# Two-layer hybrid transformer step: gated FFNs, RWKV, retention and forgetting attention

A Trainium2 kernel in raw Bass, and a series of changes to it. Each change is traced through the code, then its result is given.

A `Fori` over `DEPTH` = 2 layers runs two gated FFNs, a mixer of RWKV, retention and forgetting attention, and a gated per-layer projection on 256 prompt and 32 sample columns held feature-major in `xT`. The sync queue streams weights into the `RING` of `wc` slots and the `wd` slots. The pool queue loads states and caches, stores the mixer's results and loads `p_in`. The tensor engine writes eight PSUM banks, and the scalar and vector engines evacuate them and do the pointwise work, with mixer scratch laid over the same `arena` that serves the FFNs. Explicit semaphores order the queues against each other: those in `layer_sems` are cleared by the barrier that ends each layer, while `mixin`, `zstore`, `sh_out` and `p_in` keep counting and are waited on with a `layer` term.

## The inputs

The reference program's inputs, by name, type and shape:

~~~text
x_prompt: float32 [1, 256, 1024]
x_sample: float32 [1, 32, 1024]
cache_fox_k: float32 [2, 1, 512, 8, 64]
cache_fox_v: float32 [2, 1, 512, 8, 64]
cache_fox_logf: float32 [2, 1, 512, 8]
state_rwkv: float32 [2, 1, 4, 64, 64]
state_rwkv_shift: float32 [2, 1, 1, 864]
state_ret: float32 [2, 1, 4, 64, 64]
p_prompt: float32 [2, 1, 256, 256]
p_sample: float32 [2, 1, 32, 256]
norm_ffn1: float32 [2, 1024]
w_ffn1_gate: float32 [2, 1024, 2816]
w_ffn1_up: float32 [2, 1024, 2816]
w_ffn1_down: float32 [2, 2816, 1024]
norm_mix: float32 [2, 1024]
w_in: float32 [2, 1024, 3944]
fox_forget_bias: float32 [2, 8]
rwkv_mu: float32 [2, 864]
rwkv_w0: float32 [2, 256]
rwkv_w_up: float32 [2, 32, 256]
rwkv_a0: float32 [2, 256]
rwkv_a_up: float32 [2, 32, 256]
rwkv_g_up: float32 [2, 32, 256]
rwkv_k_k: float32 [2, 256]
rwkv_k_a: float32 [2, 256]
rwkv_r_k: float32 [2, 4, 64]
rwkv_ln_w: float32 [2, 256]
rwkv_ln_b: float32 [2, 256]
w_out: float32 [2, 1024, 1024]
norm_ffn2: float32 [2, 1024]
w_ffn2_gate: float32 [2, 1024, 2816]
w_ffn2_up: float32 [2, 1024, 2816]
w_ffn2_down: float32 [2, 2816, 1024]
w_ple_proj: float32 [2, 256, 1024]
ple_norm: float32 [2, 1024]
w_ple_gate: float32 [2, 1024, 1024]
norm_final: float32 [1024]
~~~

## The kernel

This version passes the check below. Parts that the changes do not touch are left out, as marked.

~~~python
from contextlib import ExitStack
import numpy as np
import concourse.bass as bass
from concourse import mybir
F32 = mybir.dt.float32
ALU = mybir.AluOpType
ACT = mybir.ActivationFunctionType
AX_X = mybir.AxisListType.X
P = 128
DEPTH, D, DFF = 2, 1024, 2816
TP, TS = 256, 32
T = TP + TS
PAST = 512
DB = D // P
FB = DFF // P
HD = 64
FOX_H = 8
EPS = 1e-6
RWKV_EPS = 64e-5
RET_EPS = 1e-6
RING = 4
SLOT = DB * 256
N_FFN_SLOTS = FB
N_Z_SLOTS = 16
POS_FFN = (0, N_FFN_SLOTS + N_Z_SLOTS + 4)
POS_Z = N_FFN_SLOTS
POS_OUT = POS_Z + N_Z_SLOTS
POS_PROJ = POS_FFN[1] + N_FFN_SLOTS
POS_GATE = POS_PROJ + 1
N_SLOTS = POS_GATE + 4
DSTEPS = FB // 2
N_DOWN = 4 * DSTEPS
Z_SMALL, Z_R, Z_K, Z_V = 0, 1, 3, 5
Z_TQ, Z_TK, Z_TV, Z_TG = 7, 9, 11, 13
Z_FQ, Z_FK, Z_FV, Z_FG = 15, 19, 23, 27
NZ = 31
N_SHIFTED = 7
TILES = ((0, 128), (128, 128), (256, 32))
CH = 32
NCH = T // CH
CONSTS = {}
# ... lines 42 to 49 left out
N_CONST = _at
C_EPS, C_ONE, C_REPS, C_TEPS, C_KKB, C_SMALLSC, C_SMALLM, C_SMALLA = range(8)
PARAMS = {}
# ... lines 53 to 57 left out
N_PARAM = _at
MIXIN_PER_LAYER, ZSTORE_PER_LAYER, SH_OUT_PER_LAYER, P_IN_PER_LAYER = 16 * 10, 16 * 13, 16, 16
KK_SCALE = float(2.0 ** 30)
LOG_DECAY = -float(np.exp(-0.5))
def head_of(g):
    return 64 * (g // 2), g % 2
def program(nc, wcol, wdown, x_in, p_in, consts_in, params_in, foxl_in, kc_in, vc_in, clf_in, srwkv_in, sret_in,
            nf_in, y_out, k_out, v_out, logf_out, shift_out, rwkv_out, ret_out):
    with ExitStack() as ctx:
        def sb(name, *shape):
            return ctx.enter_context(nc.sbuf_tensor(name, list(shape), F32))
# ... lines 69 to 79 left out
        ARENA = FB * T + DSTEPS * 1024
# ... lines 81 to 83 left out
        EXTRA = 4480
        extra = sb("extra", P, EXTRA)
        et = sb("et", P, 2, T)
        class Space:
            def __init__(self, t, size):
                self.t, self.size, self.at = t, size, 0
            def take(self, *shape):
                n = int(np.prod(shape))
                v = self.t[:, self.at:self.at + n]
# ... lines 93 to 99 left out
        A = Space(arena, ARENA)
# ... lines 101 to 116 left out
        X = Space(extra, EXTRA)
        tok = X.take(3, 8, 128)
        st = X.take(11, 2, HD)
        M = Space(dz.rearrange("p a b -> p (a b)"), N_SHIFTED * T)
# ... lines 121 to 123 left out
        M = Space(arena, ARENA)
# ... lines 125 to 133 left out
        R = Space(arena, ARENA)
# ... lines 135 to 143 left out
        F = Space(arena, ARENA)
# ... lines 145 to 161 left out
        bank = [ctx.enter_context(nc.psum_tensor(f"bank{i}", [P, 512], F32)) for i in range(8)]
        def c(name, rows=slice(0, P)):
            a, n = CONSTS[name]
            return con[rows, a:a + n]
        def col(i, rows=slice(0, P)):
            a = CONSTS["cols"][0] + i
            return con[rows, a:a + 1]
        def pa(name, i=0, rows=slice(0, P)):
            a = PARAMS[name][0] + i
            return par[rows, a:a + 1]
        names = ["col0", "col1", "col2", "col3", "col_used"] + [f"down{j}" for j in range(DSTEPS)] + """
            down_used down_ps x_ready sq norm_ps ln rstd h gate_ps up_ps exp_ps silu hidden z_ps z_ev
            par_in negp vchain schain sh_cp out_ps
            small e_small lowin low_ps e_low gcp ccs kraw ksq kk_ps kln rn bonin bon_ps bon_ok
            lcs dexc dend exps prods tr_ps trc mats_ps masks lev y_ps ycp d_ps lvl bv_ps bvc ua_ps uac
            u_ps u_ok s_ps s_ok o_ps o_ok gn_ps gn_sq gn_ln gn_rs gn_done
            rotsrc rot_ps rotd rtr_ps rtrc sm_ps smd kv_ps rsd ro_ps ro_ok rgate
            fu_ok fe_ok fl_ok lgf_ok fc_ok fmask vt_ps vtc fs_ps fmx fexp fpn ft_ps ftc fo_ps fo_ok fg_e fg_ok
            ss_ps smk smx sexp spn st_ps stc so_ps so_ok kcnew
            mixout pj_ps pj_cp pj_sq g_ps g_max g_exp g_t""".split()
        sems = {n: ctx.enter_context(nc.semaphore(n)) for n in names}
        S = sems
        numbers = [s.num for s in sems.values()]
        layer_sems = range(min(numbers), max(numbers) + 1)
        assert len(layer_sems) == len(names)
        for n in ("mixin", "zstore", "sh_out", "p_in"):
            S[n] = ctx.enter_context(nc.semaphore(n))
        start_sem = ctx.enter_context(nc.semaphore("start"))
        clear_sem = ctx.enter_context(nc.semaphore("zeroed"))
        end_sem = {n: ctx.enter_context(nc.semaphore("end_" + n)) for n in ("sq", "ps", "ln", "rs", "y", "st")}
        with nc.Block() as block:
            @block.sync
            def _(sp):
                sp.dma_start(xT[:], x_in).then_inc(start_sem, 16)
                sp.dma_start(con[:], consts_in).then_inc(start_sem, 16)
                sp.dma_start(nf[:], nf_in).then_inc(start_sem, 16)
                sp.wait_ge(clear_sem, 2)
                sp.dma_start(foxL[32:40, :, :], foxl_in).then_inc(start_sem, 16)
                sp.wait_ge(start_sem, 64)
            @block.gpsimd
            def _(pool):
                pool.memset(foxL[:], 0.0).then_inc(clear_sem, 1)
                pool.memset(foxR[:], 0.0).then_inc(clear_sem, 1)
                pool.wait_ge(clear_sem, 2)
                pool.memset(foxR[0:8, :], 1.0).then_inc(clear_sem, 1)
            @block.scalar
            def _(act):
                act.preload_act_table_set("natural_log_exp_and_others")
        with nc.Fori(0, DEPTH) as layer:
            with nc.Block() as block:
                @block.sync
                def _(sp):
                    sp.dma_start(par[:], params_in[layer]).then_inc(S["par_in"], 16)
                    def load_cols(p0, n):
                        for p in range(p0, p0 + n):
                            if p >= RING:
                                sp.wait_ge(S["col_used"], p - RING + 1)
                            sp.dma_start(wc[:, p % RING, :], wcol[layer, p]).then_inc(S[f"col{p % RING}"], 16)
                    def load_down(f):
                        for j in range(2 * DSTEPS):
                            n = 2 * DSTEPS * f + j
                            if j >= DSTEPS:
                                sp.wait_ge(S["down_used"], n - DSTEPS + 1)
                            elif f:
                                sp.wait_ge(S["mixout"], 1)
                            sp.dma_start(wd[:, j % DSTEPS].rearrange("p k n -> p (k n)"), wdown[layer, n])\
                              .then_inc(S[f"down{j % DSTEPS}"], 16)
                    load_cols(POS_FFN[0], N_FFN_SLOTS)
                    load_down(0)
                    load_cols(POS_Z, N_Z_SLOTS + 4)
                    load_cols(POS_FFN[1], N_FFN_SLOTS)
                    load_down(1)
                    load_cols(POS_PROJ, 5)
                @block.gpsimd
                def _(pool):
                    pool.dma_start(st[:, 0, :, :], srwkv_in[layer, 0]).then_inc(S["mixin"], 16)
                    pool.dma_start(st[:, 9, :, :], srwkv_in[layer, 1]).then_inc(S["mixin"], 16)
                    pool.wait_ge(S["z_ev"], 8 + NZ)
                    for b in range(4):
                        pool.dma_start(k_out[layer, b], zT[:, Z_FK + b, :]).then_inc(S["zstore"], 16)
                        pool.dma_start(v_out[layer, b], zT[:, Z_FV + b, :]).then_inc(S["zstore"], 16)
                    pool.wait_ge(S["sh_cp"], 1)
                    pool.dma_start(shift_out[layer], shc[:]).then_inc(S["sh_out"], 16)
                    pool.wait_ge(S["s_ok"], 18)
                    pool.dma_start(rwkv_out[layer, 0], st[:, 8, :, :]).then_inc(S["zstore"], 16)
                    pool.dma_start(rwkv_out[layer, 1], st[:, 10, :, :]).then_inc(S["zstore"], 16)
                    pool.wait_ge(S["gn_done"], 1)
                    pool.dma_start(rst[:, 0, :, :], sret_in[layer, 0]).then_inc(S["mixin"], 16)
                    pool.dma_start(rst[:, 5, :, :], sret_in[layer, 1]).then_inc(S["mixin"], 16)
                    pool.wait_ge(S["rsd"], 10)
                    pool.dma_start(ret_out[layer, 0], rst[:, 4, :, :]).then_inc(S["zstore"], 16)
                    pool.dma_start(ret_out[layer, 1], rst[:, 6, :, :]).then_inc(S["zstore"], 16)
                    pool.wait_ge(S["zstore"], layer * ZSTORE_PER_LAYER + 16 * 12)
                    pool.wait_ge(S["gn_done"], 2)
                    for b in range(4):
                        pool.dma_start(kc[:, b, 0:PAST], kc_in[layer, b]).then_inc(S["mixin"], 16)
                    pool.dma_start(vc[:], vc_in[layer]).then_inc(S["mixin"], 16)
                    pool.dma_start(clf[0:8, :], clf_in[layer]).then_inc(S["mixin"], 16)
                    pool.wait_ge(S["lgf_ok"], 1)
                    pool.dma_start(logf_out[layer], lgf[0:8, :]).then_inc(S["zstore"], 16)
                    pool.wait_ge(S["zstore"], layer * ZSTORE_PER_LAYER + 16 * 13)
                    pool.wait_ge(S["sh_out"], layer * SH_OUT_PER_LAYER + 16)
                    pool.wait_ge(S["x_ready"], 24)
                    pool.nop().then_inc(S["mixout"], 1)
                    pool.dma_start(zT[:, 16:18, :], p_in[layer]).then_inc(S["p_in"], 16)
                    pool.wait_ge(S["p_in"], layer * P_IN_PER_LAYER + 16)
                @block.scalar
                def _(act):
                    n_chain = [0]
                    def link(ins):
                        n_chain[0] += 1
                        ins.then_inc(S["schain"], 1)
                        act.wait_ge(S["schain"], n_chain[0])
                    def norm(s):
                        for b in range(DB):
                            act.wait_ge(S["x_ready"], 8 * s + b + 1)
                            act.activation(squares[s][:, b, :], xT[:, b, :], ACT.Square).then_inc(S["sq"], 1)
                        act.wait_ge(S["norm_ps"], s + 1)
                        act.activation(rs[:], bank[0][:, 0:T], ACT.Ln, bias=col(C_EPS)).then_inc(S["ln"], 1)
                        act.wait_ge(S["ln"], s + 1)
                        act.activation(rs[:], rs[:], ACT.Exp, scale=-0.5).then_inc(S["rstd"], 1)
                    def ffn(f):
                        def chunk(n, q):
                            act.wait_ge(S["gate_ps"], n + (FB * f + 1))
                            act.wait_ge(S["hidden"], n + (FB * f + 3))
                            act.activation(et[:, q % 2, :], bank[2 * q][:, 0:T], ACT.Exp, scale=-1.0)\
                               .then_inc(S["exp_ps"], 1)
                        with act.Fori(0, FB // 4) as i:
                            for q in range(4):
                                chunk(i * 4 + q, q)
                        for q in range(FB % 4):
                            chunk(FB // 4 * 4 + q, q)
# ... lines 294 to 296 left out
                    def z_copy(n, q):
                        act.wait_ge(S["z_ps"], n + 1)
                        return act.activation(zT[:, n, :] if isinstance(n, int) else zT[:, bass.ds(n, 1), :],
                                              bank[q][:, 0:T], ACT.Copy).then_inc(S["z_ev"], 1)
                    with act.Fori(0, NZ // 8) as i:
# ... lines 302 to 305 left out
                    act.wait_ge(S["small"], N_SHIFTED)
                    act.activation(esm, zT[:, Z_SMALL, :], ACT.Exp, scale=col(C_SMALLSC)).then_inc(S["e_small"], 1)
                    act.wait_ge(S["negp"], 1)
                    for i in range(4):
# ... lines 310 to 323 left out
                    act.wait_ge(S["lcs"], 2)
                    act.activation(einc, lc, ACT.Exp).then_inc(S["exps"], 1)
                    act.activation(einv, lc, ACT.Exp, scale=-1.0).then_inc(S["exps"], 1)
                    act.wait_ge(S["dexc"], 1)
                    act.activation(eexc, eexc, ACT.Exp).then_inc(S["exps"], 1)
                    act.wait_ge(S["dend"], 1)
                    act.activation(eend, eend, ACT.Exp).then_inc(S["exps"], 1)
                    for j in range(3):
                        n = TILES[j][1]
# ... lines 333 to 351 left out
                    def head_norm(which, eps):
                        act.wait_ge(S["gn_sq"], 1 + 2 * which)
                        for b in range(2):
                            act.wait_ge(S["gn_ps"], 4 * which + 3 + b)
                            act.activation(rs2[which][:, b, :], bank[4 + b][:, 0:T], ACT.Ln, bias=eps)\
                               .then_inc(S["gn_ln"], 1)
                        act.wait_ge(S["gn_ln"], 2 * which + 2)
                        act.activation(rs2[which], rs2[which], ACT.Exp, scale=-0.5).then_inc(S["gn_rs"], 1)
                    rs2 = (einv, osq)
                    head_norm(0, col(C_REPS))
                    act.wait_ge(S["gn_done"], 1)
                    for j in range(3):
                        n = TILES[j][1]
                        act.wait_ge(S["rtr_ps"], j + 1)
                        act.activation(rtok[0:n, j, :], bank[6][0:n, :], ACT.Copy).then_inc(S["rtrc"], 1)
                    act.activation(rg, zT[:, Z_TG:Z_TG + 2, :], ACT.Exp, scale=-1.0).then_inc(S["rgate"], 1)
                    head_norm(1, col(C_TEPS))
                    act.wait_ge(S["gn_done"], 2)
                    act.wait_ge(S["fu_ok"], 1)
                    link(act.activation(fe[0:8, :], fe[0:8, :], ACT.Exp))
                    act.activation(fe[0:8, :], fe[0:8, :], ACT.Ln, bias=col(C_ONE, slice(0, 8))).then_inc(S["fl_ok"], 1)
                    act.activation(fg, zT[:, Z_FG:Z_FG + 4, :], ACT.Exp, scale=-1.0).then_inc(S["fg_e"], 1)
                    for j in range(3):
                        n = TILES[j][1]
                        act.wait_ge(S["vt_ps"], j + 1)
                        act.activation(vtok[0:n, j, :], bank[6 + j % 2][0:n, :], ACT.Copy).then_inc(S["vtc"], 1)
                    for h in range(FOX_H):
# ... lines 379 to 382 left out
                        act.activation(pq[:, h % 2, 0:128], sp_[:, 0:128], ACT.Exp, scale=0.125,
                                       bias=fm[:, 8 + 2 * (h % 2):9 + 2 * (h % 2)],
                                       accum_out=fm[:, 12 + 2 * (h % 2):13 + 2 * (h % 2)]).then_inc(S["fexp"], 1)
                        act.activation(pq[:, h % 2, 128:384], sp_[:, 128:384], ACT.Exp, scale=0.125,
                                       bias=fm[:, 9 + 2 * (h % 2):10 + 2 * (h % 2)],
                                       accum_out=fm[:, 13 + 2 * (h % 2):14 + 2 * (h % 2)]).then_inc(S["fexp"], 1)
# ... lines 389 to 392 left out
                    for g in range(2):
                        act.wait_ge(S["smx"], g + 1)
                        act.activation(ps_s[:, g, 0:PAST], bank[2 * g][:, :], ACT.Exp, scale=0.125,
                                       bias=fm[:, 20 + g:21 + g], accum_out=fm[:, 22 + g:23 + g]).then_inc(S["sexp"], 1)
                        act.activation(ps_s[:, g, PAST:], ps_s[:, g, PAST:], ACT.Exp, scale=0.125,
                                       bias=fm[:, 20 + g:21 + g], accum_out=fm[:, 24 + g:25 + g]).then_inc(S["sexp"], 1)
                        act.wait_ge(S["st_ps"], 2 * g + 1)
# ... lines 400 to 405 left out
                    for b in range(DB):
                        act.wait_ge(S["pj_ps"], b + 1)
                        act.activation(zT[:, b, :], bank[b % 4][:, 0:T], ACT.Copy).then_inc(S["pj_cp"], 1)
                        act.wait_ge(S["pj_cp"], b + 1)
                        act.activation(zT[:, 8 + b, :], zT[:, b, :], ACT.Square).then_inc(S["pj_sq"], 1)
                    act.wait_ge(S["norm_ps"], 4)
                    act.activation(rs[:], bank[7][:, 0:T], ACT.Ln, bias=col(C_EPS)).then_inc(S["ln"], 1)
                    act.wait_ge(S["ln"], 4)
                    act.activation(rs[:], rs[:], ACT.Exp, scale=-0.5).then_inc(S["rstd"], 1)
                    for b in range(DB):
                        act.wait_ge(S["g_max"], b + 1)
                        act.activation(zT[:, 18 + b, :], zT[:, 18 + b, :], ACT.Exp, scale=-1.0).then_inc(S["g_exp"], 1)
                @block.vector
                def _(dve):
                    n_chain = [0]
                    def link(ins):
                        n_chain[0] += 1
                        ins.then_inc(S["vchain"], 1)
                        dve.wait_ge(S["vchain"], n_chain[0])
                    def norm(s, gains):
                        dve.wait_ge(S["rstd"], s + 1)
                        dve.wait_ge(S["x_ready"], 8 * (s + 1))
                        for b in range(DB):
                            dve.scalar_tensor_tensor(hT[:, b, :], xT[:, b, :], pa(gains, b), rs[:],
                                                     ALU.mult, ALU.mult).then_inc(S["h"], 1)
                    def ffn(f):
                        def chunk(n, q):
# ... lines 433 to 443 left out
                            dve.tensor_tensor(dst, e, bank[2 * q + 1][:, 0:T], ALU.mult).then_inc(S["hidden"], 1)
                        with dve.Fori(0, FB // 4) as i:
                            for q in range(4):
                                chunk(i * 4 + q, q)
# ... lines 448 to 453 left out
                    def sigmoid_of(e):
                        link(dve.tensor_scalar(e, e, 1.0, None, ALU.add))
                        link(dve.reciprocal(e, e))
# ... lines 457 to 499 left out
                    for b in range(2):
                        dve.wait_ge(S["kk_ps"], b + 1)
                        dve.tensor_scalar(khat[:, b, :], bank[b][:, 0:T], 1e-24, None, ALU.max).then_inc(S["kln"], 1)
                    dve.wait_ge(S["rn"], 2)
                    link(dve.tensor_tensor(kkf, kkf, khat, ALU.mult))
# ... lines 505 to 525 left out
                        def four(x):
                            return x[rows, :, 0:n]
                        def half(bk):
                            return bk[rows, 0:256].rearrange("p (g t) -> p g t", g=2)[:, :, 0:n]
                        def mask(name, k, i=0):
                            m = c(name)[rows, i * 128:i * 128 + n]
                            return m.unsqueeze(1).to_broadcast([n, k, n])
# ... lines 533 to 581 left out
                    def head_norm(which, o, sq, rstd):
                        dve.wait_ge(S["o_ok"] if which == 0 else S["ro_ok"], 6)
                        for b in range(2):
                            dve.wait_ge(S["gn_ps"], 4 * which + 1 + b)
                            link(dve.tensor_tensor(o[:, b, :], o[:, b, :], bank[2 + b][:, 0:T], ALU.subtract))
                        dve.tensor_tensor(sq, o, o, ALU.mult).then_inc(S["gn_sq"], 2)
                        dve.wait_ge(S["gn_rs"], which + 1)
                        link(dve.tensor_tensor(o, o, rstd, ALU.mult))
# ... lines 590 to 598 left out
                    for b in range(4):
                        dve.wait_ge(S["rot_ps"], b + 1)
                        link(dve.tensor_tensor(rott[:, b, :], bank[b][:, 0:T], c("sin"), ALU.mult))
                    cos4 = c("cos").unsqueeze(1).to_broadcast([P, 4, T])
                    link(dve.tensor_tensor(qk, qk, cos4, ALU.mult))
                    link(dve.tensor_tensor(qk, qk, rott, ALU.add))
                    dq, ds_ = (c(x).rearrange("p (b t) -> p b t", b=2) for x in ("dquery", "dstate"))
                    link(dve.tensor_tensor(qdec, qk[:, 0:2, :], dq, ALU.mult))
                    dve.tensor_tensor(kdec, qk[:, 2:4, :], ds_, ALU.mult).then_inc(S["rotd"], 1)
                    for j in range(3):
                        n = TILES[j][1]
                        m = (c("retmask")[0:n, :] if j < 2 else c("retmask_s")[0:n, :]).rearrange("p (g t) -> p g t", g=4)
                        for e in range(2):
                            dve.wait_ge(S["sm_ps"], 2 * j + e + 1)
                            dve.tensor_tensor(smx[0:n, j, :].rearrange("p (g t) -> p g t", g=4)[:, 2 * e:2 * e + 2, 0:n],
                                              bank[e][0:n, 0:256].rearrange("p (g t) -> p g t", g=2)[:, :, 0:n],
                                              m[:, 2 * e:2 * e + 2, :], ALU.mult).then_inc(S["smd"], 1)
                    dve.wait_ge(S["mixin"], layer * MIXIN_PER_LAYER + 64)
                    dch = c("dchunk")
                    for i in range(5):
                        old, new = (i, i + 1) if i < 4 else (5, 6)
                        dve.wait_ge(S["kv_ps"], 5)
                        if 1 <= i < 4:
                            dve.wait_ge(S["rsd"], 2 * i)
                        for b in range(2):
                            s = 128 * (i // 2) + 64 * b
                            dve.scalar_tensor_tensor(rst[:, new, b, :], rst[:, old, b, :],
# ... lines 626 to 640 left out
                    dve.wait_ge(S["gn_done"], 2)
                    dve.wait_ge(S["zstore"], layer * ZSTORE_PER_LAYER + 16 * 12)
                    e8 = slice(0, 8)
                    link(dve.tensor_scalar(fu[e8, :], zT[e8, Z_SMALL, :], pa("bf", 0, e8), None, ALU.add))
                    link(dve.tensor_scalar(fe[e8, :], fu[e8, :], -1.0, None, ALU.mult))
                    dve.tensor_tensor(fe[e8, :], fe[e8, :], fu[e8, :], ALU.min).then_inc(S["fu_ok"], 1)
                    dve.wait_ge(S["fl_ok"], 1)
                    dve.scalar_tensor_tensor(lgf[e8, :], fu[e8, :], 0.0, fe[e8, :], ALU.min, ALU.subtract)\
                       .then_inc(S["lgf_ok"], 1)
                    dve.wait_ge(S["lgf_ok"], 1)
                    dve.wait_ge(S["mixin"], layer * MIXIN_PER_LAYER + 160)
                    w = con[e8, CONSTS["fox8"][0]:CONSTS["fox8"][0] + 8]
                    unit = foxR[e8, :]
                    link(dve.tensor_tensor_scan(cbuf[e8, 0:TP], unit[:, 0:TP], lgf[e8, 0:TP], 0.0, ALU.mult, ALU.add))
                    link(dve.tensor_tensor_scan(cbuf[e8, TP:TP + PAST], unit[:, 0:PAST], clf[e8, :], 0.0, ALU.mult, ALU.add))
                    link(dve.tensor_tensor_scan(cbuf[e8, TP + PAST:], unit[:, 0:TS], lgf[e8, TP:T],
                                                cbuf[e8, TP + PAST - 1:TP + PAST], ALU.mult, ALU.add))
                    link(dve.tensor_copy(foxR[32:40, :], cbuf[e8, :]))
                    for q0, k0, n in ((0, 0, TP), (TP, TP + PAST, TS)):
                        link(dve.tensor_tensor(foxL[e8, :, q0:q0 + n],
                                               cbuf[e8, k0:k0 + n].unsqueeze(1).to_broadcast([8, FOX_H, n]),
# ... lines 662 to 665 left out
                    for h in range(FOX_H):
# ... lines 667 to 670 left out
                        link(dve.tensor_tensor(diag, diag, c("causal").unsqueeze(1).to_broadcast([P, 2, 128]), ALU.add))
                        link(dve.tensor_reduce(fm[:, 0:1], sc[:, 0:128], AX_X, ALU.max))
                        link(dve.tensor_reduce(fm[:, 1:2], sc[:, 128:384], AX_X, ALU.max))
                        dve.tensor_scalar(fm[:, 8 + 2 * e:10 + 2 * e], fm[:, 0:2], -0.125, None, ALU.mult)\
                           .then_inc(S["fmx"], 1)
# ... lines 676 to 684 left out
                    for g in range(2):
                        dve.wait_ge(S["ss_ps"], g + 1)
                        link(dve.tensor_tensor(ps_s[:, g, PAST:], bank[2 * g + 1][:, 0:TS], c("causal4"), ALU.add))
                        link(dve.tensor_reduce(fm[:, 26:27], ps_s[:, g, PAST:], AX_X, ALU.max))
                        link(dve.tensor_reduce(fm[:, 27:28], bank[2 * g][:, :], AX_X, ALU.max))
                        link(dve.tensor_tensor(fm[:, 28:29], fm[:, 26:27], fm[:, 27:28], ALU.max))
                        dve.tensor_scalar(fm[:, 20 + g:21 + g], fm[:, 28:29], -0.125, None, ALU.mult).then_inc(S["smx"], 1)
                        dve.wait_ge(S["sexp"], 2 * g + 2)
# ... lines 693 to 699 left out
                                          fg[rows, :, TP:T], ALU.mult).then_inc(S["so_ok"], 1)
                    for b in range(DB):
                        dve.wait_ge(S["out_ps"], b + 1)
                        dve.tensor_tensor(xT[:, b, :], bank[b][:, 0:T], xT[:, b, :], ALU.add).then_inc(S["x_ready"], 1)
                    norm(2, "n2")
                    ffn(1)
                    dve.wait_ge(S["rstd"], 4)
                    for b in range(DB):
                        link(dve.scalar_tensor_tensor(zT[:, b, :], zT[:, b, :], pa("pn", b), rs[:], ALU.mult, ALU.mult))
                    for b in range(DB):
                        dve.wait_ge(S["g_ps"], b + 1)
                        dve.tensor_scalar(zT[:, 18 + b, :], bank[b][:, 0:T], -80.0, None, ALU.max).then_inc(S["g_max"], 1)
                    for b in range(DB):
                        dve.wait_ge(S["g_exp"], b + 1)
                        sigmoid_of(zT[:, 18 + b, :])
                        link(dve.tensor_tensor(zT[:, b, :], zT[:, b, :], zT[:, 18 + b, :], ALU.mult))
                    for b in range(DB):
                        dve.tensor_tensor(xT[:, b, :], xT[:, b, :], zT[:, b, :], ALU.add).then_inc(S["x_ready"], 1)
                @block.tensor
                def _(pe):
                    def slot(p):
                        return wc[:, p % RING, :].rearrange("p (k n) -> p k n", k=DB)
                    def norm(s):
                        for b in range(DB):
                            pe.wait_ge(S["sq"], 8 * s + b + 1)
                            mm = pe.matmul(bank[0][:, 0:T], c("mean"), squares[s][:, b, :], start=(b == 0), stop=(b == DB - 1))
                        mm.then_inc(S["norm_ps"], 1)
                    def arrived(p, more=0):
                        pe.wait_ge(S[f"col{p % RING}"], more * 16 + 16 * (p // RING + 1))
# ... lines 729 to 767 left out
                    def heads(fn):
                        for g in range(4):
                            fn(g, *head_of(g))
# ... lines 771 to 773 left out
                    def z_slot(i, s, blocks=2):
# ... lines 775 to 786 left out
                        pe.nop().then_inc(S["col_used"], 1)
                    with pe.Fori(0, NZ // 8) as i:
                        for s in range(4):
                            z_slot(i, s)
# ... lines 791 to 801 left out
                    pe.wait_ge(S["e_low"], 4)
                    for b in range(2):
                        pe.matmul(bank[b][:, 0:T], c("headsum"), bhat[:, b, :], start=True, stop=True)\
                          .then_inc(S["kk_ps"], 1)
                    for b in range(2):
                        pe.wait_ge(S["bonin"], b + 1)
                        pe.matmul(bank[2 + b][:, 0:T], c("headsum"), bon[:, b, :], start=True, stop=True)\
                          .then_inc(S["bon_ps"], 1)
                    pe.wait_ge(S["prods"], 1)
                    pe.wait_ge(S["mixin"], layer * MIXIN_PER_LAYER + 32)
                    for j in range(3):
                        t0, n = TILES[j]
                        for k in range(2):
                            if j:
                                pe.wait_ge(S["trc"], 2 * (j - 1) + k + 1)
                            srcs = ((ar[:, :, 0, :], bhat), (khat, zT[:, Z_V:Z_V + 2, :]))[k]
                            for i in range(4):
                                mm = pe.transpose(bank[k][0:n, 128 * i:128 * i + 128], srcs[i // 2][:, i % 2, t0:t0 + n],
                                                  c("ident"))
# ... lines 821 to 823 left out
                    for j in range(3):
# ... lines 825 to 840 left out
                        def four(bk, g):
                            return bk[0:n, 128 * g:128 * g + n]
                        pe.wait_ge(S["masks"], 2 * j + 2)
                        for s in range(1, 5):
# ... lines 845 to 863 left out
                            mm = pe.matmul(bank[6][0:n, HD * g:HD * g + HD], xx[0:n, g, 0:n], bv[0:n, HD * g:HD * g + HD],
                                           start=True, stop=True)
                        mm.then_inc(S["ua_ps"], 1)
                        for g in range(4):
                            par_, b = g // 2, g % 2
                            mm = pe.matmul(bank[7][64 * par_:64 * par_ + 64, 128 * b:128 * b + n],
                                           tok[0:n, j, b, 64 * par_:64 * par_ + 64], xx[0:n, g, 0:n], start=True, stop=True)
                        mm.then_inc(S["ua_ps"], 1)
                        pe.wait_ge(S["uac"], 2 * j + 2)
                    for i in range(NCH):
                        j, q = (i // 4, i % 4) if i < 8 else (2, 0)
                        rows = slice(32 * q, 32 * q + 32)
                        s_at = i if i < 8 else 9
                        if i:
                            pe.wait_ge(S["s_ok"], 2 * i)
                        for g in range(4):
                            hp, b = head_of(g)
                            mm = pe.matmul(bank[g // 2][rows, HD * b:HD * b + HD], atT[hp:hp + 64, b, CH * i:CH * i + CH],
                                           st[hp:hp + 64, s_at, b, :], start=True, stop=True)
                        mm.then_inc(S["u_ps"], 1)
                        for b in range(2):
                            for e in range(2):
                                hs = slice(64 * e, 64 * e + 64)
                                pe.matmul(bank[2 + b][hs, 0:HD], tok[rows, j, 4 + b, hs], tok[rows, j, 6 + b, hs],
                                          start=True, stop=False)
                        pe.wait_ge(S["u_ok"], 2 * i + 2)
                        for b in range(2):
                            for e in range(2):
                                hs = slice(64 * e, 64 * e + 64)
                                g = 2 * e + b
                                mm = pe.matmul(bank[2 + b][hs, 0:HD], tok[rows, j, 2 + b, hs],
                                               u0[rows, j, HD * g:HD * g + HD], start=False, stop=True)
                            mm.then_inc(S["s_ps"], 1)
                    for j in range(3):
# ... lines 898 to 914 left out
                    def head_norm(which, o, sq):
                        pe.wait_ge(S["o_ok"] if which == 0 else S["ro_ok"], 6)
                        for b in range(2):
                            pe.matmul(bank[2 + b][:, 0:T], c("headmean"), o[:, b, :], start=True, stop=True)\
                              .then_inc(S["gn_ps"], 1)
                        pe.wait_ge(S["gn_sq"], 2 * which + 2)
                        for b in range(2):
                            pe.matmul(bank[4 + b][:, 0:T], c("headmean"), sq[:, b, :], start=True, stop=True)\
                              .then_inc(S["gn_ps"], 1)
# ... lines 924 to 1061 left out
                    ffn(1)
                    pe.wait_ge(S["p_in"], layer * P_IN_PER_LAYER + 16)
                    arrived(POS_PROJ)
                    proj = wc[:, POS_PROJ % RING, :].rearrange("p (k n) -> p k n", k=2)
                    for b in range(DB):
                        if b >= 4:
                            pe.wait_ge(S["pj_cp"], b - 3)
                        for k in range(2):
                            mm = pe.matmul(bank[b % 4][:, 0:T], proj[:, k, b * 128:b * 128 + 128], zT[:, 16 + k, :],
                                           start=(k == 0), stop=(k == 1))
                        mm.then_inc(S["pj_ps"], 1)
                    pe.wait_ge(S["pj_ps"], DB)
                    pe.nop().then_inc(S["col_used"], 1)
                    pe.wait_ge(S["x_ready"], 32)
                    for b in range(DB):
                        pe.wait_ge(S["pj_sq"], b + 1)
                        mm = pe.matmul(bank[7][:, 0:T], c("mean"), zT[:, 8 + b, :], start=(b == 0), stop=(b == DB - 1))
                    mm.then_inc(S["norm_ps"], 1)
                    for s in range(4):
                        p = POS_GATE + s
                        arrived(p)
                        for cc in range(2):
                            if 2 * s + cc == 7:
                                pe.wait_ge(S["ln"], 4)
                            for k in range(DB):
                                mm = pe.matmul(bank[2 * s + cc][:, 0:T], slot(p)[:, k, cc * 128:cc * 128 + 128],
                                               xT[:, k, :], start=(k == 0), stop=(k == DB - 1))
                            mm.then_inc(S["g_ps"], 1)
            nc.all_engine_barrier(sems_to_clear=layer_sems)
        with nc.Block() as block:
            @block.scalar
            def _(act):
                for b in range(DB):
                    act.activation(hT[:, b, :], xT[:, b, :], ACT.Square).then_inc(end_sem["sq"], 1)
                act.wait_ge(end_sem["ps"], 1)
                act.activation(rs[:], bank[7][:, 0:T], ACT.Ln, bias=col(C_EPS)).then_inc(end_sem["ln"], 1)
                act.wait_ge(end_sem["ln"], 1)
                act.activation(rs[:], rs[:], ACT.Exp, scale=-0.5).then_inc(end_sem["rs"], 1)
            @block.tensor
            def _(pe):
                for b in range(DB):
                    pe.wait_ge(end_sem["sq"], b + 1)
                    mm = pe.matmul(bank[7][:, 0:T], c("mean"), hT[:, b, :], start=(b == 0), stop=(b == DB - 1))
                mm.then_inc(end_sem["ps"], 1)
            @block.vector
            def _(dve):
                dve.wait_ge(end_sem["rs"], 1)
                for b in range(DB):
                    dve.scalar_tensor_tensor(hT[:, b, :], xT[:, b, :], nf[:, b:b + 1], rs[:], ALU.mult, ALU.mult)\
                       .then_inc(end_sem["y"], 1)
            @block.sync
            def _(sp):
                for b in range(DB):
                    sp.wait_ge(end_sem["y"], b + 1)
                    sp.dma_start(y_out[:, b, :], hT[:, b, :]).then_inc(end_sem["st"], 16)
                sp.wait_ge(end_sem["st"], 16 * DB)
def constants():
    con = np.zeros((P, N_CONST), np.float32)
    def put(name, a):
        at, n = CONSTS[name]
        a = np.asarray(a, np.float64).reshape(a.shape[0], -1)
        assert a.shape[1] == n, (name, a.shape, n)
        con[:a.shape[0], at:at + n] = a
# ... lines 1125 to 1179 left out
def fox_rows():
    return np.ascontiguousarray(np.broadcast_to(-8.0 * np.eye(8, dtype=np.float32)[:, :, None], (8, FOX_H, T)))
def blocked(w, cols):
    L, d, m = w.shape
    return w.reshape(L, d // P, P, m // cols, cols).transpose(0, 3, 2, 1, 4).reshape(L, m // cols, P, -1)
def feature_major(x):
    y = np.moveaxis(x, -1, -2)
    return np.moveaxis(y.reshape(*y.shape[:-2], -1, P, y.shape[-1]), -3, -2)
def by_partition(v):
    return np.swapaxes(v.reshape(v.shape[0], -1, P), 1, 2)
# ... lines 1190 to 1192 left out
    def put(block, at, n, off=0):
        out[..., block * P + off:block * P + off + n] = w[..., at:at + n]
# ... lines 1195 to 1205 left out
def layout(i):
    L = DEPTH
    gate_up = []
    for f in ("1", "2"):
        g, u = blocked(i[f"w_ffn{f}_gate"], 256), blocked(i[f"w_ffn{f}_up"], 256)
        gate_up.append(np.stack([g, u], 2).reshape(L, -1, P, SLOT))
    z = blocked(in_blocks(i["w_in"]), 256)
    proj = i["w_ple_proj"].reshape(L, 2, P, D).transpose(0, 2, 1, 3).reshape(L, 1, P, SLOT)
    wcol = np.concatenate([gate_up[0], z, blocked(i["w_out"], 256), gate_up[1], proj, blocked(i["w_ple_gate"], 256)], 1)
    down = [i[f"w_ffn{f}_down"].reshape(L, DSTEPS, 2, P, 2, 512).transpose(0, 4, 1, 3, 2, 5).reshape(L, 2 * DSTEPS, P, 1024)
            for f in ("1", "2")]
    wdown = np.concatenate(down, 1)
    x = np.concatenate([i["x_prompt"][0], i["x_sample"][0]], 0)
    p = np.concatenate([i["p_prompt"][:, 0], i["p_sample"][:, 0]], 1)
    pr = np.zeros((L, P, N_PARAM), np.float32)
    def put(name, a):
        at, n = PARAMS[name]
        pr[:, :a.shape[1], at:at + n] = a
    def rwkv_row(v):
        full = np.zeros((L, 3944), np.float32)
        full[:, 2056:2920] = v
        return by_partition(in_blocks(full)[:, :7 * P])
    for name, key in (("n1", "norm_ffn1"), ("nm", "norm_mix"), ("n2", "norm_ffn2"), ("pn", "ple_norm"),
                      ("w0", "rwkv_w0"), ("a0", "rwkv_a0"), ("kk", "rwkv_k_k"), ("ka", "rwkv_k_a"),
                      ("lnw", "rwkv_ln_w"), ("lnb", "rwkv_ln_b")):
        put(name, by_partition(i[key]))
    put("rk", by_partition(i["rwkv_r_k"].reshape(L, 256)))
    put("mu", rwkv_row(i["rwkv_mu"]))
    put("prev", rwkv_row(i["state_rwkv_shift"][:, 0, 0]))
    put("bf", i["fox_forget_bias"][:, :, None])
    at = PARAMS["low"][0]
    pr[:, 32:64, at:at + 256] = i["rwkv_w_up"]
    pr[:, 64:96, at:at + 256] = i["rwkv_a_up"]
    pr[:, 96:128, at:at + 256] = i["rwkv_g_up"]
    def states(s):
        s = s.reshape(L, 2, 2, HD, HD).transpose(0, 2, 3, 1, 4).reshape(L, P, 2, HD)
        return np.stack([np.zeros_like(s), s], 1)
    return {
        "wcol": wcol, "wdown": wdown, "x_in": feature_major(x), "p_in": feature_major(p), "consts_in": constants(),
        "params_in": pr, "foxl_in": fox_rows(),
        "kc_in": i["cache_fox_k"][:, 0].reshape(L, PAST, 4, P).transpose(0, 2, 3, 1),
        "vc_in": i["cache_fox_v"][:, 0].reshape(L, 4, P, 512).transpose(0, 2, 1, 3),
        "clf_in": i["cache_fox_logf"][:, 0].transpose(0, 2, 1),
        "srwkv_in": states(i["state_rwkv"][:, 0].transpose(0, 1, 3, 2)), "sret_in": states(i["state_ret"][:, 0]),
        "nf_in": by_partition(i["norm_final"][None])[0],
    }
OUTS = {"y_out": (P, DB, T), "k_out": (DEPTH, 4, P, T), "v_out": (DEPTH, 4, P, T), "logf_out": (DEPTH, 8, T),
        "shift_out": (DEPTH, P, N_SHIFTED, 2), "rwkv_out": (DEPTH, 2, P, 2, HD), "ret_out": (DEPTH, 2, P, 2, HD)}
def unlayout(o):
    L = DEPTH
    def halves(a):
        return a[..., :TP, :], a[..., TP:, :]
    y = o["y_out"].transpose(2, 1, 0).reshape(T, D)
    yp, ys = (a[None] for a in halves(y))
    kp, ks = (a.reshape(L, 1, -1, FOX_H, HD) for a in halves(o["k_out"].transpose(0, 3, 1, 2).reshape(L, T, 512)))
    vp, vs = (a.reshape(L, 1, -1, FOX_H, HD) for a in halves(o["v_out"].transpose(0, 3, 1, 2).reshape(L, T, 512)))
    lp, ls = (a[:, None] for a in halves(o["logf_out"].transpose(0, 2, 1)))
    row = o["shift_out"].transpose(0, 3, 2, 1).reshape(L, 2, 7 * P)
    sh = np.concatenate([row[..., P:3 * P], row[..., 32:64], row[..., 3 * P:7 * P], row[..., 64:128]], -1)
    def states(s):
        return s.reshape(L, 2, 2, HD, 2, HD).transpose(0, 1, 4, 2, 3, 5).reshape(L, 2, 4, HD, HD)
    rw = states(o["rwkv_out"]).transpose(0, 1, 2, 4, 3)
    rt = states(o["ret_out"])
    outs = (yp, ys, kp, vp, lp, rw[:, 0:1], sh[:, 0][:, None, None], rt[:, 0:1],
            ks, vs, ls, rw[:, 1:2], sh[:, 1][:, None, None], rt[:, 1:2])
    return tuple(np.ascontiguousarray(a) for a in outs)
def build(nc, shapes):
    args = {n: nc.dram_tensor(n, s, F32, kind="ExternalInput").ap() for n, s in shapes.items()}
    args |= {n: nc.dram_tensor(n, s, F32, kind="ExternalOutput").ap() for n, s in OUTS.items()}
    program(nc, **args)
def kernel(**inputs):
    from concourse import bacc
    from concourse.bass_utils import run_bass_kernel_spmd as run
    arrays = {n: np.ascontiguousarray(a) for n, a in layout({k: np.asarray(v) for k, v in inputs.items()}).items()}
    nc = bacc.Bacc("TRN2", target_bir_lowering=False, num_devices=1)
    build(nc, {n: a.shape for n, a in arrays.items()})
    r = run(nc, [arrays], core_ids=[0])
    return unlayout({n: r.results[0][n] for n in OUTS})
~~~

## The check

Each version is built for the chip and then run in the instruction-level simulator with its race detector on. The run must end, and the outputs must be finite and agree with the reference within bounds. A version can fail by a data race (a PSUM bank conflict among them), a semaphore race, a deadlock, NaN or inf, wrong values, a read of memory that it has not written, or a refusal by the build. The simulator fills memory that was never written with NaN and refuses most reads of bytes that still belong to an earlier tile.

## Change 1, to the kernel above

This one passes the check and is taken as given; some later changes start from it.

~~~diff
--- before.py
+++ after.py
@@ -649,6 +649,9 @@
                        .then_inc(S["lgf_ok"], 1)
                     dve.wait_ge(S["lgf_ok"], 1)
                     dve.wait_ge(S["mixin"], layer * MIXIN_PER_LAYER + 160)
+                    one = c("upto")
+                    ones = c("cos")
+                    del one, ones
                     w = con[e8, CONSTS["fox8"][0]:CONSTS["fox8"][0] + 8]
                     unit = foxR[e8, :]
                     link(dve.tensor_tensor_scan(cbuf[e8, 0:TP], unit[:, 0:TP], lgf[e8, 0:TP], 0.0, ALU.mult, ALU.add))
@@ -870,6 +873,7 @@
                                            tok[0:n, j, b, 64 * par_:64 * par_ + 64], xx[0:n, g, 0:n], start=True, stop=True)
                         mm.then_inc(S["ua_ps"], 1)
                         pe.wait_ge(S["uac"], 2 * j + 2)
+                    pe.wait_ge(S["mixin"], layer * MIXIN_PER_LAYER + 32)
                     for i in range(NCH):
                         j, q = (i // 4, i % 4) if i < 8 else (2, 0)
                         rows = slice(32 * q, 32 * q + 32)
@@ -1269,15 +1273,16 @@
     outs = (yp, ys, kp, vp, lp, rw[:, 0:1], sh[:, 0][:, None, None], rt[:, 0:1],
             ks, vs, ls, rw[:, 1:2], sh[:, 1][:, None, None], rt[:, 1:2])
     return tuple(np.ascontiguousarray(a) for a in outs)
-def build(nc, shapes):
+def build(shapes):
+    import concourse.bacc as bacc
+    nc = bacc.Bacc("TRN2", target_bir_lowering=False, num_devices=1)
     args = {n: nc.dram_tensor(n, s, F32, kind="ExternalInput").ap() for n, s in shapes.items()}
     args |= {n: nc.dram_tensor(n, s, F32, kind="ExternalOutput").ap() for n, s in OUTS.items()}
     program(nc, **args)
+    return nc
 def kernel(**inputs):
-    from concourse import bacc
     from concourse.bass_utils import run_bass_kernel_spmd as run
     arrays = {n: np.ascontiguousarray(a) for n, a in layout({k: np.asarray(v) for k, v in inputs.items()}).items()}
-    nc = bacc.Bacc("TRN2", target_bir_lowering=False, num_devices=1)
-    build(nc, {n: a.shape for n, a in arrays.items()})
+    nc = build({n: a.shape for n, a in arrays.items()})
     r = run(nc, [arrays], core_ids=[0])
     return unlayout({n: r.results[0][n] for n in OUTS})
~~~

## Change 2, to the kernel above

~~~diff
--- before.py
+++ after.py
@@ -808,7 +808,6 @@
                         pe.matmul(bank[2 + b][:, 0:T], c("headsum"), bon[:, b, :], start=True, stop=True)\
                           .then_inc(S["bon_ps"], 1)
                     pe.wait_ge(S["prods"], 1)
-                    pe.wait_ge(S["mixin"], layer * MIXIN_PER_LAYER + 32)
                     for j in range(3):
                         t0, n = TILES[j]
                         for k in range(2):
@@ -870,6 +869,7 @@
                                            tok[0:n, j, b, 64 * par_:64 * par_ + 64], xx[0:n, g, 0:n], start=True, stop=True)
                         mm.then_inc(S["ua_ps"], 1)
                         pe.wait_ge(S["uac"], 2 * j + 2)
+                    pe.wait_ge(S["mixin"], 32)
                     for i in range(NCH):
                         j, q = (i // 4, i % 4) if i < 8 else (2, 0)
                         rows = slice(32 * q, 32 * q + 32)
~~~

The change moves the tensor engine's `mixin` wait from before the transposes to before the `NCH` loop and writes its threshold as 32, without the `layer` term. Two things are to be checked: whether no tensor instruction ahead of the new position reads `st`, and whether reaching 32 on `mixin` means, on every pass of `layer`, that this pass's `srwkv_in` loads have landed.

Between the old position and the new one, the printed transposes read `ar`, `bhat`, `khat` and `zT[:, Z_V:Z_V + 2, :]`, and the printed matmuls read `xx`, `bv` and `tok`. The tensor engine's printed reads of `st` are in the `NCH` loop, behind the new position. The move itself takes no printed read of `st` ahead of its wait.

`mixin` is created after `layer_sems` is computed, and the assert ties that range to `names` alone, so the barrier at the end of a layer does not clear it. Each layer adds 2 + 2 + 4 + 1 + 1 = 10 DMAs of 16. In layer 0 the count starts at 0, and 32 means that both `srwkv_in` loads have landed. Layer 1 starts at 160, because the vector engine waited for all ten loads in layer 0.

In layer 1 `pe.wait_ge(S["mixin"], 32)` is thus true before the pool queue issues anything. At `i = 0` the matmul reads `st[hp:hp + 64, 0, b, :]` while layer 1's DMA into slot 0 can still be writing it, and no other printed tensor wait before it counts that DMA.

Verdict: it fails with a data race.

Result: the version failed with a data race.

~~~text
RaceCondition: Single-core race (core 0)
READ(extra) without proper synchronization with prior op WRITE(extra) that updates mixin to 176, but this READ only waited on mixin >= 160. The prior op is SDMA packets on SWDGE queue 0 (qPoolDynamic) engines 0,1,2,3,4,5,6,7,8,9,10,11,12,13,14,15 (#25 on engine 0).
Prior Instruction I-775 :  PL DMACopy out=[dt.float32@extra_set+3072:[[4480, 128], [1, 128]], R64[Pool_bcreg0_lo:Pool_bcreg0_hi]] in=[dt.float32@srwkv_in_set:R[Pool_tmp_773][[128, 128], [1, 128]], R64[Pool_bcreg0_lo:Pool_bcreg0_hi]] queue=qPoolDynamic mode=Copy oob_is_err=True cce_op=AluOpType.bypass single_packet=False ant_dge_precooked=False  update:S[mixin]+=16
[cut]
~~~

## Change 3, on top of change 1

~~~diff
--- before.py
+++ after.py
@@ -811,7 +811,6 @@
                         pe.matmul(bank[2 + b][:, 0:T], c("headsum"), bon[:, b, :], start=True, stop=True)\
                           .then_inc(S["bon_ps"], 1)
                     pe.wait_ge(S["prods"], 1)
-                    pe.wait_ge(S["mixin"], layer * MIXIN_PER_LAYER + 32)
                     for j in range(3):
                         t0, n = TILES[j]
                         for k in range(2):
@@ -873,7 +872,6 @@
                                            tok[0:n, j, b, 64 * par_:64 * par_ + 64], xx[0:n, g, 0:n], start=True, stop=True)
                         mm.then_inc(S["ua_ps"], 1)
                         pe.wait_ge(S["uac"], 2 * j + 2)
-                    pe.wait_ge(S["mixin"], layer * MIXIN_PER_LAYER + 32)
                     for i in range(NCH):
                         j, q = (i // 4, i % 4) if i < 8 else (2, 0)
                         rows = slice(32 * q, 32 * q + 32)
~~~

The change removes both of the tensor engine's `mixin` waits at `layer * MIXIN_PER_LAYER + 32`, the one before the transposes and the one before the `NCH` loop. Two things are to be checked: whether another wait orders the `srwkv_in` loads before the matmuls that read `st[:, 0]` and `st[:, 9]`, and whether the vector engine's reads of those slots are ordered after the loads.

The pool block's first two instructions are SWDGE loads into `st[:, 0, :, :]` and `st[:, 9, :, :]`, whose only completion signal is 16 each on `mixin`. On the tensor queue, the last wait ahead of the `NCH` loop is now `pe.wait_ge(S["uac"], 2 * j + 2)`, which reaches 6 at `j = 2`. `uac` is waited on after the `ua_ps` products in banks 6 and 7, those products are made from `xx`, `bv` and `tok`, and no printed line ties `uac` to the loads. At `i = 0` the loop skips the `s_ok` wait, so the first matmul reads `st[hp:hp + 64, 0, b, :]` with no printed wait that counts the load.

On the vector engine the printed `mixin` waits ask for `+ 64` and `+ 160`. The first stands after the `rot_ps` and `sm_ps` stages of retention, and the second in the forgetting-attention part. Neither stands ahead of the tensor engine's first `u_ps` product.

This already breaks in layer 0, where `mixin` starts at 0: slot 0 is read while its DMA may still be writing it. Slot 9 at `i = 8` has lost its wait in the same way.

Verdict: it fails with a data race.

Result: the version failed with a data race.

~~~text
RaceCondition: Single-core race (core 0)
READ(extra) without proper synchronization with prior op WRITE(extra) that updates mixin to 16, but this READ only waited on mixin >= 0. The prior op is SDMA packets on SWDGE queue 0 (qPoolDynamic) engines 0,1,2,3,4,5,6,7,8,9,10,11,12,13,14,15 (#0 on engine 0).
Prior Instruction I-775 :  PL DMACopy out=[dt.float32@extra_set+3072:[[4480, 128], [1, 128]], R64[Pool_bcreg0_lo:Pool_bcreg0_hi]] in=[dt.float32@srwkv_in_set:R[Pool_tmp_773][[128, 128], [1, 128]], R64[Pool_bcreg0_lo:Pool_bcreg0_hi]] queue=qPoolDynamic mode=Copy oob_is_err=True cce_op=AluOpType.bypass single_packet=False ant_dge_precooked=False  update:S[mixin]+=16
[cut]
~~~

## Change 4, to the kernel above

~~~diff
--- before.py
+++ after.py
@@ -413,8 +413,8 @@
                     act.wait_ge(S["ln"], 4)
                     act.activation(rs[:], rs[:], ACT.Exp, scale=-0.5).then_inc(S["rstd"], 1)
                     for b in range(DB):
-                        act.wait_ge(S["g_max"], b + 1)
-                        act.activation(zT[:, 18 + b, :], zT[:, 18 + b, :], ACT.Exp, scale=-1.0).then_inc(S["g_exp"], 1)
+                        act.wait_ge(S["g_ps"], b + 1)
+                        act.activation(zT[:, 18 + b, :], bank[b][:, 0:T], ACT.Exp, scale=-1.0).then_inc(S["g_exp"], 1)
                 @block.vector
                 def _(dve):
                     n_chain = [0]
@@ -613,7 +613,7 @@
                             dve.tensor_tensor(smx[0:n, j, :].rearrange("p (g t) -> p g t", g=4)[:, 2 * e:2 * e + 2, 0:n],
                                               bank[e][0:n, 0:256].rearrange("p (g t) -> p g t", g=2)[:, :, 0:n],
                                               m[:, 2 * e:2 * e + 2, :], ALU.mult).then_inc(S["smd"], 1)
-                    dve.wait_ge(S["mixin"], layer * MIXIN_PER_LAYER + 64)
+                    dve.wait_ge(S["mixin"], 64)
                     dch = c("dchunk")
                     for i in range(5):
                         old, new = (i, i + 1) if i < 4 else (5, 6)
~~~

The change makes the scalar engine's gate `Exp` wait on `g_ps` and read `bank[b]`, keeps the vector engine's `g_max` loop, and sets the vector engine's `mixin` threshold to 64. Two things are to be checked: whether the two engines' accesses to `bank[b]` and `zT[:, 18 + b, :]` are ordered, and whether `mixin` at 64 means each layer's `sret_in` loads into `rst` have landed.

In the gate stage the tensor engine closes one group per bank, `bank[2 * s + cc]`, and increments `g_ps` once for each. For `b = 0` the scalar engine now waits for `g_ps` at 1 and reads `bank[0][:, 0:T]`. The vector engine's loop also waits for `g_ps` at 1 and reads `bank[0][:, 0:T]`. One increment releases both. The scalar engine no longer waits on `g_max`, and the vector engine's wait on `g_exp` comes only after its whole clamp loop, so neither read is ordered against the other.

Both reads span all 128 partitions of one bank. The Trainium skill's page "PSUM — Partial Sum Buffer" counts two engines on the same bank and quadrant as a collision, read against read included. Both instructions also write `zT[:, 18 + b, :]` unordered, so the clamped product can replace the exponential.

The threshold 64 is right in layer 0, where `layer * MIXIN_PER_LAYER` is 0. In layer 1 `mixin` already holds 160, so that wait says nothing about the new `sret_in` loads: a second fault, unless a line left out orders them. Layer 0 reaches its gate stage before that, so the collision on `bank[0]` is met first.

Verdict: it fails with a data race.

Result: the version failed with a data race.

~~~text
PsumBankConflict: PSUM bank conflict (core 0): DVE READ(bank0) and the earlier Activation READ(bank0) both use PSUM bank 0, partitions 0-31, and nothing orders them: the earlier instruction is Activation instruction #215 and engine DVE is only synchronized with Activation instructions through #214. Two engines may not access one 2048-byte PSUM bank within the same 32-partition quadrant at the same time, reads included and whether or not their bytes overlap (here partitions 0-127 on Activation and 0-127 on DVE): the bank is one single-ported RAM per partition and the hardware does not arbitrate. On trn2 the NEFF runs to completion and NRT reports TRAINIUM_NC_ERROR_TYPE_PSUM_COLLISION (NRT_EXEC_COMPLETED_WITH_ERR, code 1004), a colliding read can return corrupted data and a colliding Activation or DVE write is mostly dropped; measured for every pairing of a PE write, an Activation read or write and a DVE read or write in one block, clean across quadrants and across banks. Order the two with a semaphore wait, or put them on different banks. (neuron-cc's scheduler fences such pairs, in a pass concourse does not run; Tile serializes the accesses to each PSUM bank.)
[cut]
~~~

## Change 5, on top of change 1

~~~diff
--- before.py
+++ after.py
@@ -873,7 +873,6 @@
                                            tok[0:n, j, b, 64 * par_:64 * par_ + 64], xx[0:n, g, 0:n], start=True, stop=True)
                         mm.then_inc(S["ua_ps"], 1)
                         pe.wait_ge(S["uac"], 2 * j + 2)
-                    pe.wait_ge(S["mixin"], layer * MIXIN_PER_LAYER + 32)
                     for i in range(NCH):
                         j, q = (i // 4, i % 4) if i < 8 else (2, 0)
                         rows = slice(32 * q, 32 * q + 32)
~~~

The change removes the tensor engine's `mixin` wait directly before the `NCH` loop and keeps the one with the same threshold ahead of the transposes. Two things are to be checked: whether the kept wait orders both `srwkv_in` loads before every matmul that reads `st`, and whether no DMA rewrites `st[:, 0]` or `st[:, 9]` between that wait and the last of those matmuls.

`mixin` counts 16 per DMA, and the two `srwkv_in` loads are the first on it in each layer. The loads into `rst` that follow stand behind `s_ok` at 18 and `gn_done`. A layer's total is 160, the vector engine waits for all of it, and the `layer` term follows that total, so the kept threshold `layer * MIXIN_PER_LAYER + 32` is met only by both loads in full. The kept wait is on the tensor queue ahead of the transposes. The matmuls with `st[hp:hp + 64, s_at, b, :]` come later on that queue, which runs matmuls in program order: slot 0 at `i = 0`, slot 9 at `i = 8`.

`EXTRA` is 4480 columns. `tok` takes 3 × 8 × 128 = 3072 of them and `st` takes 11 × 2 × 64 = 1408, which fills the buffer exactly. In the pool block the only DMAs that write `st` are those two loads. The `rwkv_out` stores read slots 8 and 10. The next DMA load of slots 0 and 9 belongs to the next layer, behind `nc.all_engine_barrier`, so what the kept wait established still holds at `i = 8`.

Verdict: it passes the check.

Result: the version passed the check.
